# A change to a kernel

A Trainium2 kernel in Tile. Each change is traced through the code before it is run; then its result is given, and at the end why.

## The reference

~~~python
import math
import jax, jax.numpy as jnp
from jax import lax
import numpy as np
D_MODEL = 1024
BATCH = 1
SEQ = 2048
DEPTH = 1
MIX_WIDTH = D_MODEL
ATT_WIDTH = MIX_WIDTH // 2
POOL_WIDTH = MIX_WIDTH - ATT_WIDTH
HEAD_DIM = 64
N_Q_HEADS = ATT_WIDTH // HEAD_DIM
N_KV_HEADS = 2
Q_PER_KV = N_Q_HEADS // N_KV_HEADS
KV_WIDTH = N_KV_HEADS * HEAD_DIM
Q_BLOCK = 128
GRID_W = 64
AXIS_ROPE_DIM = HEAD_DIM // 2
ROPE_THETA = 10000.0
POOL_WINDOWS = (2, 4, 8, 16)
N_POOL_GROUPS = len(POOL_WINDOWS)
POOL_GROUP_DIM = POOL_WIDTH // N_POOL_GROUPS
IN_PROJ_WIDTH = ATT_WIDTH + 2 * KV_WIDTH + POOL_WIDTH
D_FF = 2816
CONV_W = 3
N_MOD = 6
EPS = 1e-6
kernel_name = "hybrid_gqa_pool_convffn_adaln_block"
def rmsnorm(x, g):
    xf = x.astype(jnp.float32)
    y = xf * lax.rsqrt(jnp.mean(xf * xf, axis=-1, keepdims=True) + EPS)
    return (y * g.astype(jnp.float32)).astype(x.dtype)
def axial_rope_tables(T):
    rows = T // GRID_W
    row = jnp.repeat(jnp.arange(rows), GRID_W).astype(jnp.float32)
    col = jnp.tile(jnp.arange(GRID_W), rows).astype(jnp.float32)
    inv = 1.0 / (ROPE_THETA ** (jnp.arange(0, AXIS_ROPE_DIM, 2, dtype=jnp.float32) / AXIS_ROPE_DIM))
    ang_r = row[:, None] * inv[None, :]
    ang_c = col[:, None] * inv[None, :]
    return jnp.cos(ang_r), jnp.sin(ang_r), jnp.cos(ang_c), jnp.sin(ang_c)
def rotate_chunk(u, cos, sin):
    half = AXIS_ROPE_DIM // 2
    u1, u2 = u[..., :half], u[..., half:]
    cos = cos[None, :, None, :]
    sin = sin[None, :, None, :]
    return jnp.concatenate([u1 * cos - u2 * sin, u2 * cos + u1 * sin], axis=-1)
def apply_axial_rope(u, tables):
    cr, sr, cc, sc = tables
    uf = u.astype(jnp.float32)
    out = jnp.concatenate([rotate_chunk(uf[..., :AXIS_ROPE_DIM], cr, sr),
                           rotate_chunk(uf[..., AXIS_ROPE_DIM:], cc, sc)], axis=-1)
    return out.astype(u.dtype)
def blocked_gqa(q, k, v):
    B, T = q.shape[0], q.shape[1]
    nb = T // Q_BLOCK
    q = q * jnp.asarray(1.0 / math.sqrt(HEAD_DIM), q.dtype)
    qb = q.reshape(B, nb, Q_BLOCK, N_KV_HEADS, Q_PER_KV, HEAD_DIM).transpose(1, 0, 2, 3, 4, 5)
    def one_block(qblk):
        s = jnp.einsum('bqkgd,bskd->bkgqs', qblk, k).astype(jnp.float32)
        p = jax.nn.softmax(s, axis=-1).astype(v.dtype)
        return jnp.einsum('bkgqs,bskd->bqkgd', p, v)
    o = lax.map(one_block, qb)
    return o.transpose(1, 0, 2, 3, 4, 5).reshape(B, T, N_Q_HEADS * HEAD_DIM)
def centred_mean_minus_self(u, w):
    B, T, C = u.shape
    uf = u.astype(jnp.float32)
    S = jnp.concatenate([jnp.zeros((B, 1, C), jnp.float32), jnp.cumsum(uf, axis=1)], axis=1)
    t = jnp.arange(T)
    lo = jnp.maximum(t - w // 2, 0)
    hi = jnp.minimum(t + w // 2 - 1, T - 1)
    win = S[:, hi + 1] - S[:, lo]
    cnt = (hi - lo + 1).astype(jnp.float32)[None, :, None]
    return (win / cnt - uf).astype(u.dtype)
def pool_mixer(u, w_pool, pool_scale):
    B, T, _ = u.shape
    ug = u.reshape(B, T, N_POOL_GROUPS, POOL_GROUP_DIM)
    pooled = jnp.stack([centred_mean_minus_self(ug[:, :, g], POOL_WINDOWS[g])
                        for g in range(N_POOL_GROUPS)], axis=2)
    mixed = jnp.einsum('btgc,gcd->btgd', pooled, w_pool)
    return mixed.reshape(B, T, POOL_WIDTH) * pool_scale
def conv_gated_ffn(h, w_up, conv_w, conv_b, w_down):
    u = h @ w_up
    up = jnp.pad(u, ((0, 0), (1, 1), (0, 0)))
    u = up[:, :-2] * conv_w[0] + up[:, 1:-1] * conv_w[1] + up[:, 2:] * conv_w[2] + conv_b
    gate, val = u[..., :D_FF], u[..., D_FF:]
    return (jax.nn.silu(gate) * val) @ w_down
def setup_inputs(seed: int = 0) -> dict:
    key = jax.random.key(seed)
    ks = jax.random.split(key, 16)
    f32 = jnp.float32
    nrm = lambda k, shape, s: jax.random.normal(k, shape, f32) * s
    return {
        "x": nrm(ks[0], (BATCH, SEQ, D_MODEL), 1.0),
        "c": nrm(ks[1], (BATCH, D_MODEL), 1.0),
        "w_ada": nrm(ks[2], (DEPTH, D_MODEL, N_MOD * D_MODEL), 0.5 * D_MODEL ** -0.5),
        "b_ada": nrm(ks[3], (DEPTH, N_MOD * D_MODEL), 0.01),
        "norm1_g": 1.0 + nrm(ks[4], (DEPTH, D_MODEL), 0.02),
        "w_in": nrm(ks[5], (DEPTH, D_MODEL, IN_PROJ_WIDTH), D_MODEL ** -0.5),
        "q_norm_g": 1.0 + nrm(ks[6], (DEPTH, HEAD_DIM), 0.02),
        "k_norm_g": 1.0 + nrm(ks[7], (DEPTH, HEAD_DIM), 0.02),
        "w_pool": nrm(ks[8], (DEPTH, N_POOL_GROUPS, POOL_GROUP_DIM, POOL_GROUP_DIM), POOL_GROUP_DIM ** -0.5),
        "pool_scale": 1.0 + nrm(ks[9], (DEPTH, POOL_WIDTH), 0.1),
        "w_out": nrm(ks[10], (DEPTH, MIX_WIDTH, D_MODEL), MIX_WIDTH ** -0.5),
        "norm2_g": 1.0 + nrm(ks[11], (DEPTH, D_MODEL), 0.02),
        "w_up": nrm(ks[12], (DEPTH, D_MODEL, 2 * D_FF), D_MODEL ** -0.5),
        "conv_w": nrm(ks[13], (DEPTH, CONV_W, 2 * D_FF), CONV_W ** -0.5),
        "conv_b": nrm(ks[14], (DEPTH, 2 * D_FF), 0.01),
        "w_down": nrm(ks[15], (DEPTH, D_FF, D_MODEL), D_FF ** -0.5),
    }
def reference(x, c, w_ada, b_ada, norm1_g, w_in, q_norm_g, k_norm_g, w_pool, pool_scale,
              w_out, norm2_g, w_up, conv_w, conv_b, w_down):
    B, T, D = x.shape
    tables = axial_rope_tables(T)
    c_act = jax.nn.silu(c)
    for l in range(DEPTH):
        mod = c_act @ w_ada[l] + b_ada[l]
        sh1, sc1, g1, sh2, sc2, g2 = [m[:, None, :] for m in jnp.split(mod, N_MOD, axis=-1)]
        h = rmsnorm(x, norm1_g[l]) * (1.0 + sc1) + sh1
        proj = h @ w_in[l]
        o0 = ATT_WIDTH
        o1 = o0 + KV_WIDTH
        o2 = o1 + KV_WIDTH
        q = proj[..., :o0].reshape(B, T, N_Q_HEADS, HEAD_DIM)
        k = proj[..., o0:o1].reshape(B, T, N_KV_HEADS, HEAD_DIM)
        v = proj[..., o1:o2].reshape(B, T, N_KV_HEADS, HEAD_DIM)
        u_pool = proj[..., o2:]
        q = apply_axial_rope(rmsnorm(q, q_norm_g[l]), tables)
        k = apply_axial_rope(rmsnorm(k, k_norm_g[l]), tables)
        att = blocked_gqa(q, k, v)
        pool = pool_mixer(u_pool, w_pool[l], pool_scale[l])
        mix = jnp.concatenate([att, pool], axis=-1) @ w_out[l]
        x = x + g1 * mix
        h2 = rmsnorm(x, norm2_g[l]) * (1.0 + sc2) + sh2
        x = x + g2 * conv_gated_ffn(h2, w_up[l], conv_w[l], conv_b[l], w_down[l])
    return x
_drawn_inputs = setup_inputs
def setup_inputs(seed=0):
    import zlib
    import numpy as np
    out = dict(_drawn_inputs(seed))
    spreads = {}
    factors = {'b_ada': 5.252,
     'norm1_g': 8.0,
     'q_norm_g': 8.0,
     'k_norm_g': 8.0,
     'pool_scale': 2.97,
     'norm2_g': 8.0,
     'conv_b': 34.441}
    for name, (base, spread) in spreads.items():
        noise = np.random.default_rng([zlib.crc32(name.encode()), seed]).standard_normal(out[name].shape)
        drawn = base * np.exp(spread * noise) if base else spread * noise
        out[name] = __import__('jax').numpy.asarray(drawn.astype(out[name].dtype))
    for name, factor in factors.items():
        out[name] = (out[name] * factor).astype(out[name].dtype)
    return out
~~~

## The kernel

This version passes the check below. Parts that the changes do not touch are left out, as marked.

~~~python
from contextlib import ExitStack
import numpy as np
import concourse.bass as bass
import concourse.tile as tile
from concourse import mybir
from concourse.masks import make_identity
from concourse._compat import with_exitstack
F32 = mybir.dt.float32
F32R = mybir.dt.float32r
AF = mybir.ActivationFunctionType
ALU = mybir.AluOpType
AX = mybir.AxisListType
PSUM = bass.MemoryType.PSUM
P = 128
T = 2048
D = 1024
KD = D // P
NH = 8
HD = 64
NKV = 2
NG = 4
D_FF = 2816
NF = D_FF // P
EPS = 1e-6
BT = 256
NB = T // BT
QC = 512
NC = T // QC
NKT = T // P
HT = 1024
SL = 342
def step(gen, n=1):
    for _ in range(n):
        try:
            next(gen)
        except StopIteration:
            return False
    return True
def drain(gen):
    for _ in gen:
        pass
@with_exitstack
def hybrid_block(ctx: ExitStack, tc: tile.TileContext, x, c, w_ada, b_ada, norm1_g, w_in,
# ... lines 44 to 46 left out
    V, S, G, PE, SP = nc.vector, nc.scalar, nc.gpsimd, nc.tensor, nc.sync
# ... lines 48 to 53 left out
    def rows(v):
        return v.rearrange("(a p) -> a p", p=P)
# ... lines 56 to 64 left out
    const = ctx.enter_context(tc.tile_pool(name="const", bufs=1))
    ident = const.tile([P, P], F32, name="ident")
    make_identity(nc, ident)
    identr = const.tile([P, P], F32R, name="identr")
    V.tensor_copy(out=identr, in_=ident)
    ones = const.tile([P, P], F32, name="ones")
    G.memset(ones, 1.0)
    onesz = const.tile([P, 192], F32, name="onesz")
    G.memset(onesz, 0.0)
    G.memset(onesz[:, 64:128], 1.0)
    onesr = const.tile([P, 192], F32R, name="onesr")
    V.tensor_copy(out=onesr, in_=onesz)
    mhalf = const.tile([P, 16], F32, name="mhalf")
    G.memset(mhalf, -0.5)
    cols = const.tile([P, 256], F32, name="cols")
    mod_c = const.tile([P, 4, KD], F32, name="mod_c")
    CC, CB, CN1, CN2, CPS, CCB, CW = 0, 8, 56, 64, 72, 76, 128
    def wcol(tap, j):
        n = tap * 44 + j
        return cols[:, CW + n:CW + n + 1] if n < 128 else cols[:, 120 + n - 128:121 + n - 128]
    def rstd_of(pool, ss, n, inv):
        r = pool.tile([P, n], F32, tag=f"rstd{n}", name="rstd", bufs=2)
        G.tensor_scalar(out=r, in0=ss, scalar1=inv, scalar2=EPS, op0=ALU.mult, op1=ALU.add)
        G.tensor_tensor(out=r, in0=r, in1=mhalf[:, 0:n], op=ALU.pow)
        return r
    with tc.tile_pool(name="p1", bufs=1) as p1, \
            tc.tile_pool(name="ps1", bufs=1, space=PSUM) as ps1:
        rows_a = p1.tile([P, P], F32, tag="rows", name="rows_a", bufs=2)
# ... lines 93 to 101 left out
        rows_b = p1.tile([P, P], F32, tag="rows", name="rows_b", bufs=2)
        SP.dma_start(out=rows_b, in_=cw[0:128])
        tp = ps1.tile([P, 512], F32, tag="tp", name="tpc", bufs=2)
        PE.transpose(out=tp[:, 0:128], in_=rows_a, identity=ident)
        PE.transpose(out=tp[:, 128:256], in_=rows_b, identity=ident)
        V.tensor_copy(out=cols, in_=tp[:, 0:256])
        cact = const.tile([P, KD], F32, name="cact")
        S.activation(out=cact, in_=cols[:, CC:CC + 8], func=AF.Silu)
        g10 = p1.tile([P, 10, HD], F32, name="g10")
        qkrow = p1.tile([1, 128], F32, name="qkrow")
        SP.dma_start(out=qkrow[:, 0:64], in_=q_norm_g.unsqueeze(0))
        SP.dma_start(out=qkrow[:, 64:128], in_=k_norm_g.unsqueeze(0))
        gq = ps1.tile([P, 512], F32, tag="tp", name="gq", bufs=2)
# ... lines 115 to 117 left out
        def big(tag):
            t = p1.tile([P, KD, BT], F32R, tag=tag, name=f"big_{tag}", bufs=2).bitcast(F32)
            t = t.rearrange("p k t -> p (k t)")
            return [t[:, 0:D], t[:, D:2 * D]]
        def small(tag, shape, dtype=F32R, bufs=1):
            t = p1.tile(shape, dtype, tag=tag, name=f"small_{tag}", bufs=bufs)
            if dtype is F32R:
                t = t.bitcast(F32)
            if len(shape) == 3:
                t = t.rearrange("p a b -> p (a b)")
            elif len(shape) == 4:
                t = t.rearrange("p a b c -> p (a b c)")
            return t[:, 0:D]
        def gen_acc(sec, acc, stage, ahead=2):
            was = []
            def load(k):
                if k < KD:
                    was.append(stage())
                    SP.dma_start(out=was[k], in_=w_ada[k * P:(k + 1) * P, sec * D:(sec + 1) * D])
# ... lines 137 to 148 left out
        def mod_col(sec, slot, acc):
            ps = ps1.tile([P, 512], F32, tag="pu", name=f"mc{sec}", bufs=2)
            for j in range(KD):
                PE.matmul(ps[:, j:j + 1], acc[:, j * P:(j + 1) * P], ones[:, 0:1], start=True, stop=True)
            V.tensor_tensor(out=mod_c[:, slot], in0=ps[:, 0:KD],
                            in1=cols[:, CB + 8 * sec:CB + 8 * sec + 8], op=ALU.add)
        def mod_scale(slot, cn):
            V.scalar_tensor_tensor(out=mod_c[:, slot], in0=mod_c[:, slot], scalar=1.0,
                                   in1=cols[:, cn:cn + 8], op0=ALU.add, op1=ALU.mult)
        def new_acc(sec):
            return p1.tile([P, D], F32, tag="macc", name=f"macc{sec}", bufs=1)
        def stage():
            return p1.tile([P, D], F32, tag="stage", name="stage", bufs=2)
        def gen_col(sec, slot, cn=None):
            acc = new_acc(sec)
            yield from gen_acc(sec, acc, stage)
            for _ in range(4):
                yield
            mod_col(sec, slot, acc)
            if cn is not None:
                mod_scale(slot, cn)
            yield
        def gen_row(sec, slot):
            acc = new_acc(sec)
            yield from gen_acc(sec, acc, stage)
            brow = stage()
            SP.dma_start(out=brow[0:1], in_=b_ada[sec * D:(sec + 1) * D].unsqueeze(0))
            for _ in range(4):
                yield
            for n in range(2):
                ps = ps1.tile([P, 512], F32, tag="pu", name=f"mr{sec}_{n}", bufs=2)
                PE.matmul(ps, ones, acc[:, n * 512:(n + 1) * 512], start=True, stop=False)
                PE.matmul(ps, ones[0:1, :], brow[0:1, n * 512:(n + 1) * 512], start=False, stop=True)
                V.tensor_copy(out=acc[:, n * 512:(n + 1) * 512], in_=ps)
                yield
            if slot == 1:
                SP.dma_start(out=g_scr, in_=acc)
                return
            wss = {}
            ks = (4, 5, 6, 7, 0, 1, 2, 3)
            for i, k in enumerate(ks):
                for k_ in ks[i:i + 2]:
                    if k_ not in wss:
                        wss[k_] = stage()
                        SP.dma_start(out=wss[k_], in_=w_out[k_ * P:(k_ + 1) * P])
                yield
                ws = wss[k]
                V.tensor_tensor(out=ws, in0=ws, in1=acc, op=ALU.mult)
                wh = p1.tile([P, D], F32R, tag="woh", name=f"woh{k}", bufs=1)
                S.copy(out=wh, in_=ws)
                V.tensor_tensor(out=ws, in0=ws, in1=wh.bitcast(F32), op=ALU.subtract)
                SP.dma_start(out=wo_scr[0, k * P:(k + 1) * P], in_=wh.bitcast(F32))
                SP.dma_start(out=wo_scr[1, k * P:(k + 1) * P], in_=ws)
                yield
        hts = {}
        def gen_h(b):
            xns = []
            for t in range(2):
                tok = b * BT + t * P
                xt = p1.tile([P, D], F32, tag="xt", name=f"xt{tok}", bufs=2)
                SP.dma_start(out=xt, in_=x[tok:tok + P])
                xn = p1.tile([P, D], F32, tag="xn", name=f"xn{tok}", bufs=2)
                ss = p1.tile([P, 1], F32, tag="ss", name=f"ss{tok}", bufs=2)
                S.activation(out=xn, in_=xt, func=AF.Square, accum_out=ss)
                r = rstd_of(p1, ss, 1, 1.0 / D)
                V.tensor_scalar(out=xn, in0=xt, scalar1=r, scalar2=None, op0=ALU.mult)
                xns.append(xn)
            yield
            h_hi = p1.tile([P, KD, BT], F32R, tag="h_hi", name=f"h_hi{b}", bufs=2)
            h_lo = p1.tile([P, KD, BT], F32R, tag="h_lo", name=f"h_lo{b}", bufs=2)
            hts[b] = (h_hi, h_lo)
            for kp in range(KD // 2):
                tp = ps1.tile([P, 2, BT], F32, tag="tp", name=f"tp{b}_{kp}", bufs=2)
                hf = p1.tile([P, 2, BT], F32, tag="hf", name=f"hf{b}_{kp}", bufs=2)
                for i in range(2):
                    k = 2 * kp + i
                    for t in range(2):
                        PE.transpose(out=tp[:, i, t * P:(t + 1) * P], in_=xns[t][:, k * P:(k + 1) * P],
                                     identity=ident)
                        yield
                for i in range(2):
                    k = 2 * kp + i
                    S.activation(out=hf[:, i], in_=tp[:, i], func=AF.Identity,
                                 scale=mod_c[:, 0, k:k + 1], bias=mod_c[:, 1, k:k + 1])
                V.tensor_copy(out=h_hi[:, 2 * kp:2 * kp + 2], in_=hf)
                V.tensor_tensor(out=h_lo[:, 2 * kp:2 * kp + 2], in0=hf,
                                in1=h_hi[:, 2 * kp:2 * kp + 2].bitcast(F32), op=ALU.subtract)
        h0 = gen_h(0)
        bufs_a = [stage(), stage()] + big("h_hi") + big("h_lo") + big("h_hi") + big("h_lo")
        acc_sc = small("woh", [P, D])
        acc_sh = new_acc(0)
        it = [0]
        def stage_a():
            it[0] += 1
            return bufs_a[(it[0] - 1) % len(bufs_a)]
        drain(gen_acc(1, acc_sc, stage_a, 8))
        step(h0)
        mod_col(1, 0, acc_sc)
        mod_scale(0, CN1)
        drain(gen_acc(0, acc_sh, stage_a, 8))
        mod_col(0, 1, acc_sh)
        wi_hi = p1.tile([P, KD, 1280], F32R, name="wi_hi")
        wi_lo = p1.tile([P, KD, 1280], F32R, name="wi_lo")
        bufs_w = [stage(), stage(), small("qst", [P, NH, P], F32), small("qhl", [P, NH, 2, HD]),
                  small("mst0", [P, NG, 264]), small("mst1", [P, NG, 264])]
        for n, c0 in enumerate((768, 896, 1024, 1152, 0, 128, 256, 384, 512, 640)):
            ws = bufs_w[n % len(bufs_w)].rearrange("p (k f) -> p k f", k=KD)
            cs = slice(c0, c0 + P)
            SP.dma_start(out=ws, in_=w_in[:, cs].rearrange("(k p) f -> p k f", p=P))
            S.copy(out=wi_hi[:, :, cs], in_=ws)
            V.tensor_tensor(out=wi_lo[:, :, cs], in0=ws, in1=wi_hi[:, :, cs].bitcast(F32), op=ALU.subtract)
            if n == 1:
                drain(h0)
        wp_hi = p1.tile([P, NG, P], F32R, name="wp_hi")
        wp_lo = p1.tile([P, NG, P], F32R, name="wp_lo")
        wps = stage()[:, 0:NG * P].rearrange("p (g d) -> p g d", g=NG)
        SP.dma_start(out=wps, in_=w_pool.rearrange("g c d -> c g d"))
        S.copy(out=wp_hi, in_=wps)
        V.tensor_tensor(out=wp_lo, in0=wps, in1=wp_hi.bitcast(F32), op=ALU.subtract)
        edge = p1.tile([P, NG, 16], F32, name="edge")
        for g in range(NG):
# ... lines 270 to 276 left out
        UW = BT + 24
        prev_u = [None] * NG
        def gen_u(b, us):
            h_hi, h_lo = hts[b]
            last = b == NB - 1
            for g in range(NG):
                u = p1.tile([P, UW], F32, tag=f"u{g}", name=f"u{b}_{g}", bufs=2)
                if b == 0:
                    G.memset(u[:, 0:16], 0.0)
                else:
                    G.tensor_copy(out=u[:, 0:16], in_=prev_u[g][:, BT:BT + 16])
                if last:
                    G.memset(u[:, BT + 16:BT + 24], 0.0)
                ps = ps1.tile([P, 512], F32, tag="pu", name=f"pu{b}_{g}", bufs=2)
                n = 0
                cs = slice(768 + g * P, 768 + (g + 1) * P)
                for k in range(KD):
                    for w_, h_ in ((wi_hi, h_hi), (wi_hi, h_lo), (wi_lo, h_hi)):
                        PE.matmul(ps[:, 0:BT], w_[:, k, cs], h_[:, k], start=n == 0, stop=n == 23)
                        n += 1
                        yield
                S.copy(out=u[:, 16:16 + BT], in_=ps[:, 0:BT])
                prev_u[g] = u
                us.append(u)
        def gen_qkv(b, t, later):
            h_hi, h_lo = hts[b]
            E = V if b == NB - 1 else G
            ts_ = slice(t * P, (t + 1) * P)
            tok = b * BT + t * P
            pa = ps1.tile([P, 512], F32, tag="pq", name=f"pa{tok}", bufs=3)
            pb = ps1.tile([P, 512], F32, tag="pq", name=f"pb{tok}", bufs=3)
            n = 0
            for k in range(KD):
                for h_, w_ in ((h_hi, wi_hi), (h_hi, wi_lo), (h_lo, wi_hi)):
                    PE.matmul(pa[:, 0:384], h_[:, k, ts_], w_[:, k, 0:384], start=n == 0, stop=n == 23)
                    PE.matmul(pb[:, 0:384], h_[:, k, ts_], w_[:, k, 384:768], start=n == 0, stop=n == 23)
                    n += 1
                    yield
            raw = p1.tile([P, 10, HD], F32, tag="raw", name=f"raw{tok}", bufs=1)
            rf = raw.rearrange("p h d -> p (h d)")
            S.copy(out=rf[:, 0:384], in_=pa[:, 0:384])
            S.copy(out=rf[:, 384:640], in_=pb[:, 0:256])
            vst = p1.tile([P, NKV, P], F32R, tag="vst", name=f"vst{tok}", bufs=2)
            for a in range(NKV):
                pv = pb[:, 256 + 64 * a:320 + 64 * a]
                vh = vst[:, a, 64 - 64 * a:128 - 64 * a]
                S.copy(out=vh, in_=pv)
                V.tensor_tensor(out=vst[:, a, 64 * a:64 * a + 64], in0=pv, in1=vh.bitcast(F32),
                                op=ALU.subtract)
            SP.dma_start(out=v_scr[tok:tok + P], in_=vst.bitcast(F32))
            cs_t = p1.tile([P, 2, HD], F32, tag="rope", name=f"rope{tok}", bufs=2)
            SP.dma_start(out=cs_t, in_=rope[tok:tok + P])
            t1 = p1.tile([P, 10, HD], F32, tag="t1", name=f"t1{tok}", bufs=1)
            E.tensor_tensor(out=t1, in0=raw, in1=raw, op=ALU.mult)
            V.tensor_tensor(out=raw, in0=raw, in1=g10, op=ALU.mult)
            ss = p1.tile([P, 10], F32, tag="ss10", name=f"ss10{tok}", bufs=2)
            V.tensor_reduce(out=ss, in_=t1, axis=AX.X, op=ALU.add)
            r = rstd_of(p1, ss, 10, 1.0 / HD)
            V.tensor_tensor(out=raw, in0=raw, in1=r.unsqueeze(2).broadcast_to([P, 10, HD]), op=ALU.mult)
            sn = cs_t[:, 1].rearrange("p (x y i) -> p x y i", x=2, y=2)
            for y in range(2):
                for ax in range(2):
                    o_ = t1.rearrange("p h (x y i) -> p h x y i", x=2, y=2)[:, :, ax, y]
                    i_ = raw.rearrange("p h (x y i) -> p h x y i", x=2, y=2)[:, :, ax, 1 - y]
                    E.tensor_tensor(out=o_, in0=i_, in1=sn[:, ax, y].unsqueeze(1).broadcast_to([P, 10, 16]),
                                    op=ALU.mult)
            E.tensor_tensor(out=raw, in0=raw, in1=cs_t[:, 0].unsqueeze(1).broadcast_to([P, 10, HD]),
                            op=ALU.mult)
            V.tensor_tensor(out=raw, in0=raw, in1=t1, op=ALU.add)
            qhl = p1.tile([P, NH, 2, HD], F32R, tag="qhl", name=f"qhl{tok}", bufs=1)
            V.tensor_copy(out=qhl[:, :, 0], in_=raw[:, 0:8])
            V.tensor_tensor(out=qhl[:, :, 1], in0=raw[:, 0:8], in1=qhl[:, :, 0].bitcast(F32),
                            op=ALU.subtract)
            khl = p1.tile([P, NKV, 4, HD], F32R, tag="khl", name=f"khl{tok}", bufs=1)
            for i in range(2):
                V.tensor_copy(out=khl[:, :, i], in_=raw[:, 8:10])
            V.tensor_tensor(out=khl[:, :, 2], in0=raw[:, 8:10], in1=khl[:, :, 0].bitcast(F32),
                            op=ALU.subtract)
            V.tensor_copy(out=khl[:, :, 3], in_=ones.rearrange("p (a d) -> p a d", a=2))
            later.append((tok, qhl, khl))
        def gen_tr(tok, qhl, khl):
            tr = ps1.tile([P, 4, P], F32R, tag="tr", name=f"trk{tok}", bufs=1)
            for a in range(NKV):
                for i in range(2):
                    PE.transpose(out=tr[:, 2 * i + a],
                                 in_=khl[:, a, 2 * i:2 * i + 2].rearrange("p a d -> p (a d)"),
                                 identity=identr)
                    yield
            kst = p1.tile([P, 2 * NKV, P], F32, tag="kst", name=f"kst{tok}", bufs=1)
            S.copy(out=kst, in_=tr.bitcast(F32))
            SP.dma_start(out=k_scr[:, :, :, tok:tok + P].rearrange("i a p t -> p (i a) t"), in_=kst)
            qst = p1.tile([P, NH, P], F32, tag="qst", name=f"qst{tok}", bufs=1)
            for hb in range(2):
                tr = ps1.tile([P, 4, P], F32R, tag="tr", name=f"tr{tok}_{hb}", bufs=1)
                for h in range(4):
                    PE.transpose(out=tr[:, h], in_=qhl[:, hb * 4 + h].rearrange("p a d -> p (a d)"),
                                 identity=identr)
                    yield
                S.copy(out=qst[:, hb * 4:hb * 4 + 4], in_=tr.bitcast(F32))
            SP.dma_start(out=q_scr[:, :, tok:tok + P].rearrange("h p t -> p h t"), in_=qst)
        def windows(b, us):
            last = b == NB - 1
            nout = BT + (8 if last else 0)
            L = 16 + BT + (8 if last else 0)
            res = []
            for g in range(NG):
                u = us[g]
                w = 2 << g
                src, n = u, L
                for lev in range(g + 1):
                    sh = 1 << lev
                    dst = p1.tile([P, UW], F32, tag=f"win{lev % 2}", name=f"win{b}_{g}_{lev}", bufs=1)
                    G.tensor_tensor(out=dst[:, 0:n - sh], in0=src[:, 0:n - sh], in1=src[:, sh:n], op=ALU.add)
                    src, n = dst, n - sh
                off = 8 - w // 2
                pf = p1.tile([P, 264], F32, tag="pf", name=f"pf{b}_{g}", bufs=1)
                V.scalar_tensor_tensor(out=pf[:, 0:nout], in0=src[:, off:off + nout], scalar=1.0 / w,
                                       in1=u[:, 8:8 + nout], op0=ALU.mult, op1=ALU.subtract)
                fix = []
                if b == 0:
                    fix.append((8, 0))
                if last:
                    fix.append((256, 8))
                for i0, e0 in fix:
                    V.tensor_tensor(out=pf[:, i0:i0 + 8], in0=src[:, off + i0:off + i0 + 8],
                                    in1=edge[:, g, e0:e0 + 8], op=ALU.mult)
                    V.tensor_tensor(out=pf[:, i0:i0 + 8], in0=pf[:, i0:i0 + 8],
                                    in1=u[:, 8 + i0:16 + i0], op=ALU.subtract)
                ph = p1.tile([P, 264], F32R, tag="ph", name=f"ph{b}_{g}", bufs=2)
                pl = p1.tile([P, 264], F32R, tag="pl", name=f"pl{b}_{g}", bufs=2)
                V.tensor_copy(out=ph[:, 0:nout], in_=pf[:, 0:nout])
                V.tensor_tensor(out=pl[:, 0:nout], in0=pf[:, 0:nout], in1=ph[:, 0:nout].bitcast(F32),
                                op=ALU.subtract)
                res.append((ph, pl))
                yield res
        def gen_mix(b, us):
            nout = BT + (8 if b == NB - 1 else 0)
            t0 = b * BT
            mst = [p1.tile([P, NG, 264], F32R, tag=f"mst{i}", name=f"mst{b}_{i}", bufs=1) for i in range(2)]
            wg = windows(b, us)
            res = next(wg)
            for _ in range(3):
                yield
            for g in range(NG):
                if g + 1 < NG:
                    next(wg)
                ph, pl = res[g]
                for _ in range(3):
                    yield
                ps = ps1.tile([P, 512], F32, tag="pu", name=f"pm{b}_{g}", bufs=2)
                for n, (w_, h_) in enumerate(((wp_hi, ph), (wp_hi, pl), (wp_lo, ph))):
                    PE.matmul(ps[:, 0:nout], w_[:, g], h_[:, 0:nout], start=n == 0, stop=n == 2)
                    yield
                sc = cols[:, CPS + g:CPS + g + 1]
                S.mul(out=mst[0][:, g, 0:nout], in_=ps[:, 0:nout], mul=sc)
                V.scalar_tensor_tensor(out=mst[1][:, g, 0:nout], in0=ps[:, 0:nout], scalar=sc,
                                       in1=mst[0][:, g, 0:nout].bitcast(F32), op0=ALU.mult, op1=ALU.subtract)
            i0 = 8 if b == 0 else 0
            for i in range(2):
                SP.dma_start(out=mix_scr[i, :, :, t0 - 8 + i0:t0 - 8 + nout].rearrange("g p t -> p g t"),
                             in_=mst[i][:, :, i0:nout].bitcast(F32))
        def chain(*gens):
            for g in gens:
                yield from g
        late = chain(gen_row(2, 0), gen_col(3, 2), gen_col(4, 3, CN2), gen_row(5, 1))
        old_tr, old_mix = [], None
        for b in range(NB):
            us, later = [], []
            last = b == NB - 1
            nxt = gen_h(b + 1) if not last else iter(())
            tr0 = gen_tr(*old_tr[0]) if old_tr else iter(())
            tr1 = gen_tr(*old_tr[1]) if old_tr else iter(())
            mix = gen_mix(*old_mix) if old_mix else iter(())
            parts = [gen_u(b, us), gen_qkv(b, 0, later), gen_qkv(b, 1, later)]
            if last:
                parts = parts[1:] + parts[:1]
                drain(tr0)
            n = 0
            for _ in chain(*parts):
                n += 1
                if n == 2:
                    step(nxt)
                if last:
                    if n >= 16 and n % 2 == 0:
                        step(tr1)
                    if n >= 10 and n % 2 == 0:
                        step(mix)
                    if n == 90:
                        drain(tr1)
                        drain(mix)
                        tr0 = gen_tr(*later[0])
                    if n > 90 and n % 4 == 0:
                        step(tr0)
                else:
                    if n >= 50 and n % 2 == 0:
                        step(tr0)
                    if n >= 64 and n % 3 == 0:
                        step(nxt)
                    if n == 92:
                        drain(tr0)
                    if n >= 112:
                        step(tr1)
                    if n >= 20 and n % 4 == 1:
                        step(mix)
                if n % 8 == 6:
                    step(late)
            drain(tr0)
            drain(nxt)
            drain(tr1)
            drain(mix)
            old_tr, old_mix = later, (b, us)
            hts.pop(b)
        drain(late)
        drain(gen_tr(*old_tr[1]))
        drain(gen_mix(*old_mix))
    ctx3 = ctx.enter_context(ExitStack())
    with tc.tile_pool(name="po", bufs=1, side="right", reuse_waits="tile") as po, \
            tc.tile_pool(name="ps2", bufs=1, space=PSUM, reuse_waits="tile") as ps2:
        ctx2 = ExitStack()
        px = ctx2.enter_context(tc.tile_pool(name="px", bufs=1, side="right", reuse_waits="tile"))
        p2 = ctx2.enter_context(tc.tile_pool(name="p2", bufs=1, reuse_waits="tile"))
        kA = p2.tile([P, NKV, T], F32R, name="kA")
        kB = p2.tile([P, NKV, T], F32R, name="kB")
        vt = p2.tile([P, NKT, 5 * HD], F32R, name="vt")
        wo_hi = po.tile([P, KD, D], F32R, name="wo_hi")
        wo_lo = po.tile([P, KD, D], F32R, name="wo_lo")
        def load_kv(a):
            for t0, t1 in ((0, T - BT), (T - BT, T)):
                for i, m in enumerate((kA, kB)):
                    G.dma_start(out=m[:, a, t0:t1], in_=k_scr[i, a, :, t0:t1])
            G.dma_start(out=vt[:, :, 192 * a:192 * a + P], in_=v_scr[:, a].rearrange("(n p) d -> p n d", p=P))
        def load_wo(k):
            for i, m in enumerate((wo_hi, wo_lo)):
                G.dma_start(out=m[:, k:k + 4],
                            in_=wo_scr[i, k * P:(k + 4) * P].rearrange("(k p) n -> p k n", p=P))
        V.tensor_copy(out=vt[:, :, 128:192], in_=ones[:, 0:64].unsqueeze(1).broadcast_to([P, NKT, 64]))
        units = [(c_, h) for c_ in range(NC) for h in range(NH)]
        NU = len(units)
        qtiles = {}
        def load_q(u):
            if u >= NU:
                return
            c_, h = units[u]
            qa = p2.tile([P, QC], F32R, tag="qa", name=f"qa{u}", bufs=3)
            qb = p2.tile([P, QC], F32R, tag="qb", name=f"qb{u}", bufs=3)
            cs = slice(c_ * QC, (c_ + 1) * QC)
            G.dma_start(out=qa, in_=q_scr[h, :, cs])
            G.dma_start(out=qb[0:64], in_=q_scr[h, 0:64, cs])
            qtiles[u] = (qa, qb)
        def gen_max(u):
# ... lines 527 to 529 left out
            mx = p2.tile([P, 4, 4], F32, tag="mx", name=f"mx{u}", bufs=2)
            for qt in range(4):
                for j in range(4):
                    ps = ps2.tile([P, 512], F32, tag="mx", name=f"pmx{u}_{qt}_{j}", bufs=2)
# ... lines 534 to 537 left out
            nm = p2.tile([P, 4], F32R, tag="nm", name=f"nm{u}", bufs=2)
            V.tensor_reduce(out=nm, in_=mx, axis=AX.X, op=ALU.max, negate=True)
            row = ps2.tile([P, 512], F32, tag="mx", name=f"row{u}", bufs=2)
            yield
            for qt in range(4):
                PE.matmul(row[0:1, qt * P:(qt + 1) * P], nm[:, qt:qt + 1], identr, start=True, stop=True)
            S.copy(out=qb[64:65, :], in_=row[0:1, :])
            yield
        att = {}
        open_units = {}
        ONE_PE = 2
        def gen_unit(u):
# ... lines 550 to 552 left out
            acc = p2.tile([P, QC], F32, tag="acc", name=f"acc{u}", bufs=1)
            A = ps2.tile([P, 512], F32, tag="A", name=f"A{u}", bufs=1)
            B = ps2.tile([P, 512], F32, tag="B", name=f"B{u}", bufs=1)
            o64 = slice(64 * a, 64 * a + P)
            pend = []
            first = []
            def pv(kt, ph, pl):
                PE.matmul(A, vt[:, kt, 192 * a:192 * a + P], ph, start=kt == 0, stop=kt == NKT - 1)
                PE.matmul(B, vt[:, kt, 64 + 64 * a:192 + 64 * a], pl, start=kt == 0, stop=False)
                if kt >= NKT - ONE_PE:
                    PE.matmul(B, onesr[:, o64], ph, start=False, stop=False)
            for kt in range(NKT):
                ks = slice(kt * P, (kt + 1) * P)
                s = ps2.tile([P, 512], F32, tag="S", name=f"S{u}_{kt}", bufs=3)
                PE.matmul(s, kA[:, a, ks], qa, start=True, stop=False)
                PE.matmul(s, kB[0:65, a, ks], qb[0:65], start=False, stop=True)
                ph = p2.tile([P, QC], F32R, tag="ph", name=f"ph{u}_{kt}", bufs=3)
                pl = p2.tile([P, QC], F32R, tag="pl", name=f"pl{u}_{kt}", bufs=3)
# ... lines 571 to 589 left out
            o1 = p2.tile([P, QC], F32, tag="o1", name=f"o1{u}", bufs=2)
            rb = p2.tile([P, QC], F32, tag="rb", name=f"rb{u}", bufs=1)
            rc = p2.tile([P, 4], F32, tag="rc", name=f"rc{u}", bufs=2)
# ... lines 593 to 603 left out
        def finish(u):
            c_, h = units[u]
            o1, rb, dr = open_units.pop(u)
            if h == 0:
                pool = po if c_ % 2 else px
                att[c_] = pool.tile([P, 4, QC], F32R, tag="atth", name=f"atth{c_}", bufs=1), \
                    pool.tile([P, 4, QC], F32R, tag="attl", name=f"attl{c_}", bufs=1)
            if h % 2 == 0:
                att["f"] = px.tile([P, QC], F32, tag="att", name=f"att{u}", bufs=1)
# ... lines 613 to 620 left out
        def gen_out(c_, half, wait=0):
            cs = slice(c_ * QC, (c_ + 1) * QC)
            if half == 1:
                src = []
                for i in range(2):
                    m = px.tile([P, NG, QC], F32R, tag=f"mix{i}", name=f"mix{i}_{c_}", bufs=1)
# ... lines 627 to 635 left out
            for t in range(4):
                tok = c_ * QC + t * P
                ts_ = slice(t * P, (t + 1) * P)
                for n in range(2):
                    ns = slice(n * 512, (n + 1) * 512)
                    x1 = po.tile([P, 512], F32, tag="x1", name=f"x1{tok}_{n}_{half}", bufs=2)
                    SP.dma_start(out=x1, in_=x[tok:tok + P, ns] if half == 1 else x1_scr[tok:tok + P, ns])
                    ps = ps2.tile([P, 512], F32, tag="misc", name=f"po{tok}_{n}_{half}", bufs=1)
# ... lines 644 to 651 left out
        def gen_ln2(t, x1, xn, hf, ptag, stat):
            tok = t * P
            SP.dma_start(out=x1, in_=x1_scr[tok:tok + P])
            ss = stat.tile([P, 1], F32, tag="ss2", name=f"ss2{tok}", bufs=2)
# ... lines 656 to 661 left out
            for q in range(2):
                tp = ps2.tile([P, 4, P], F32, tag=ptag, name=f"tp2{tok}_{q}", bufs=1 if ptag == "misc" else 3)
# ... lines 664 to 670 left out
        def ln2_early(t):
            xt = px.tile([P, NG, QC], F32R, tag="mix0", name=f"lx{t}", bufs=1)
            ht = px.tile([P, NG, QC], F32R, tag="mix1", name=f"lh{t}", bufs=1)
            xt = xt.bitcast(F32).rearrange("p g t -> p (g t)")
            ht = ht.bitcast(F32).rearrange("p g t -> p (g t)")
            yield from gen_ln2(t, xt[:, 0:D], xt[:, D:2 * D], ht[:, 0:D], "misc", p2)
# ... lines 677 to 717 left out
        pa = ctx3.enter_context(tc.tile_pool(name="pa", bufs=1, reuse_waits="tile"))
        PARTS = ((0, 768, 386), (768, 768, 386), (1536, 512, 258))
        OPS = ("b11", "t2", "b21", "t3", "t1", "t4", "b22")
        def raw4(name):
            return pa.tile([P, D], F32, tag="raw4", name=name, bufs=3)
        def raw2(name):
            return pa.tile([P, 512], F32, tag="raw2", name=name, bufs=3)
        def gen_ops(p, res):
            o0, no, N = PARTS[p]
            t = {}
            for nm in OPS:
                t[nm] = tuple(pa.tile([P, 4, 386], F32R, tag=f"{nm}{i}", name=f"{nm}{i}_{p}", bufs=1)
# ... lines 730 to 734 left out
            for k in range(4):
# ... lines 736 to 748 left out
                b11, b12, b21, b22 = hb[0][:, 0:N], hb[0][:, N:2 * N], hb[1][:, 0:N], hb[1][:, N:2 * N]
                def split(nm, src, eng):
                    h_, l_ = t[nm][0][:, k, 0:N], t[nm][1][:, k, 0:N]
                    if eng is S:
                        S.copy(out=h_, in_=src)
                    else:
                        V.tensor_copy(out=h_, in_=src)
                    V.tensor_tensor(out=l_, in0=src, in1=h_.bitcast(F32), op=ALU.subtract)
# ... lines 757 to 782 left out
    with tc.tile_pool(name="p3", bufs=1, reuse_waits="tile") as p3, \
            tc.tile_pool(name="ps3", bufs=1, space=PSUM, reuse_waits="tile") as ps3:
        SEQ = ("a11", "s2", "a12", "s3", "s1", "a22", "s4")
        def gen_w(p, j, res):
# ... lines 787 to 796 left out
            def split(nm, src):
                h_ = p3.tile([P, 4, P], F32R, tag="whi", name=f"wh_{nm}{p}_{j}", bufs=7)
                l_ = p3.tile([P, 4, P], F32R, tag="wlo", name=f"wl_{nm}{p}_{j}", bufs=7)
                hf, lf = h_.rearrange("p k f -> p (k f)"), l_.rearrange("p k f -> p (k f)")
                S.copy(out=hf, in_=src)
                eng = V if p == 2 and nm in ("s3", "s4") else G
                eng.tensor_tensor(out=lf, in0=src, in1=hf.bitcast(F32), op=ALU.subtract)
                w[nm] = (h_, l_)
# ... lines 805 to 825 left out
        def gen_wd(p, j, res):
            ws = p3.tile([P, D], F32, tag="wds", name=f"wds{p}_{j}", bufs=1)
# ... lines 828 to 830 left out
            for n in range(2):
                src = ws[:, n * 512:(n + 1) * 512]
                h_ = p3.tile([P, 512], F32R, tag="wdh", name=f"wdh{p}_{j}_{n}", bufs=3)
                l_ = p3.tile([P, 512], F32R, tag="wdl", name=f"wdl{p}_{j}_{n}", bufs=3)
# ... lines 835 to 840 left out
        def gen_up(p, j, wres, gres):
# ... lines 842 to 844 left out
            ug = p3.tile([P, 772], F32, tag="ug", name=f"ug{p}_{j}", bufs=1)
            uv = p3.tile([P, 772], F32, tag="uv", name=f"uv{p}_{j}", bufs=1)
            p1s = p3.tile([P, 386], F32, tag="p1s", name=f"p1s{p}_{j}", bufs=1)[:, 0:N]
            w1 = p3.tile([P, 386], F32, tag="w1", name=f"w1{p}_{j}", bufs=1)[:, 0:N]
            w7 = p3.tile([P, 386], F32, tag="w7", name=f"w7{p}_{j}", bufs=1)[:, 0:N]
            def bank(nm):
                return ps3.tile([P, 512], F32, tag="pp", name=f"pp{nm}{p}_{j}", bufs=5)[:, 0:N]
            def prod(ps, a, b):
                (ah, al), (bh, bl) = w[a], o[b]
                i = 0
                for k in range(4):
                    for l_, r_ in ((ah, bh), (ah, bl), (al, bh)):
                        PE.matmul(ps, l_[:, k], r_[:, k, 0:N], start=i == 0, stop=i == 11)
                        i += 1
                        yield
# ... lines 860 to 882 left out
            for gv, u in ((1, uv), (0, ug)):
                fj = gv * NF + j
                t_ = p3.tile([P, 768], F32, tag=f"ac{gv}", name=f"ac{gv}{p}_{j}", bufs=1)[:, 0:no]
# ... lines 886 to 895 left out
            gh = p3.tile([P, 768], F32R, tag="gh", name=f"gh{p}_{j}", bufs=2)[:, 0:no]
            gl = p3.tile([P, 768], F32R, tag="gl", name=f"gl{p}_{j}", bufs=2)[:, 0:no]
# ... lines 898 to 900 left out
        def gen_down(p, j, ys, gres, dres):
# ... lines 902 to 904 left out
            for n in range(2):
                ns = slice(n * 512, (n + 1) * 512)
                dh, dl = wd[n]
                for t in range(no // P):
                    ts_ = slice(t * P, (t + 1) * P)
                    ps = ps3.tile([P, 512], F32, tag="py", name=f"py{p}_{j}_{t}_{n}", bufs=3)
# ... lines 911 to 917 left out
        def finish_part(p, ys):
            o0, no, N = PARTS[p]
            gb = p3.tile([P, D], F32, tag="wds", name=f"gb{p}", bufs=1)
            SP.dma_start(out=gb, in_=g_scr)
            for t in range(no // P):
                tok = o0 + t * P
                xr = raw4(f"xr{p}_{t}")
                SP.dma_start(out=xr, in_=x1_scr[tok:tok + P])
                V.tensor_tensor(out=ys[t], in0=ys[t], in1=gb, op=ALU.mult)
                G.tensor_tensor(out=ys[t], in0=ys[t], in1=xr, op=ALU.add)
                SP.dma_start(out=out[tok:tok + P], in_=ys[t])
# ... lines 929 to 934 left out
        for idx, (p, j) in enumerate(seq):
            if j == 0:
                pys = ys
                ys = [p3.tile([P, D], F32, tag=f"y{t}", name=f"y{p}_{t}", bufs=1)
# ... lines 939 to 956 left out
            if j == 0 and p > 0:
                finish_part(p - 1, pys)
                ys = [p3.tile([P, D], F32, tag=f"y{t}", name=f"y{p}_{t}", bufs=1)
# ... lines 960 to 965 left out
_INS = ["x", "c", "w_ada", "b_ada", "norm1_g", "w_in", "q_norm_g", "k_norm_g", "w_pool", "pool_scale",
        "w_out", "norm2_g", "w_up", "conv_w", "conv_b", "w_down"]
def _rope_table():
    f32 = np.float32
    row = np.repeat(np.arange(T // 64), 64).astype(f32)
    col = np.tile(np.arange(64), T // 64).astype(f32)
# ... lines 972 to 982 left out
def kernel(**inputs):
# ... lines 984 to 987 left out
    for name in _INS:
        a = np.ascontiguousarray(inputs[name])
        arrays[f"in_{name}_dram"] = a
        args.append(nc.dram_tensor(f"in_{name}_dram", a.shape, mybir.dt.from_np(a.dtype),
# ... lines 992 to 994 left out
    args.append(nc.dram_tensor("in_rope_dram", tab.shape, F32, kind="ExternalInput").ap())
    args.append(nc.dram_tensor("out_0_dram", (1, T, D), F32, kind="ExternalOutput").ap())
# ... lines 997 to 1001 left out
~~~

## The check

Each version is built for the chip and then run in the instruction-level simulator with its race detector on. The run must end, and the outputs must be finite and agree with the reference within bounds. A version can fail by a data race, a semaphore race, a deadlock, NaN or inf, wrong values, a read of memory that it has not written, or a refusal by the build. The simulator fills memory that was never written with NaN and refuses most reads of bytes that still belong to an earlier tile. Tile gives a tile its slot at its first write; tiles of one tag take their slots in the order in which the code first writes them, while other ready work may be reordered; a deadlock over slots is found when the kernel is built. The race detector takes semaphore waits and drains, with what follows from them, as order. Queue order serves between TensorE's matmuls and transposes, except in the row-tile case below; on another engine it does not order a compute instruction's write after an earlier compute instruction's read, whatever the distance. It also counts as data races, when nothing orders them, two engines on one PSUM bank and 32-partition quadrant, reads included; two matmuls from different row tiles of one tiling mode into one bank and quadrant; and two Pool instructions in which different Q7 cores both read or both write the same 16 partitions, the cores being counted from each operand's start partition. A wait on an engine's compute instruction covers its earlier compute instructions. Most reads of SBUF or PSUM bytes last written under another tensor's name are refused, padding included.

## Change 1, to the kernel above

~~~diff
--- before.py
+++ after.py
@@ -230,7 +230,7 @@
                     k = 2 * kp + i
                     S.activation(out=hf[:, i], in_=tp[:, i], func=AF.Identity,
                                  scale=mod_c[:, 0, k:k + 1], bias=mod_c[:, 1, k:k + 1])
-                V.tensor_copy(out=h_hi[:, 2 * kp:2 * kp + 2], in_=hf)
+                S.copy(out=h_hi[:, 2 * kp:2 * kp + 2], in_=hf)
                 V.tensor_tensor(out=h_lo[:, 2 * kp:2 * kp + 2], in0=hf,
                                 in1=h_hi[:, 2 * kp:2 * kp + 2].bitcast(F32), op=ALU.subtract)
         h0 = gen_h(0)
@@ -298,9 +298,8 @@
                 S.copy(out=u[:, 16:16 + BT], in_=ps[:, 0:BT])
                 prev_u[g] = u
                 us.append(u)
-        def gen_qkv(b, t, later):
+        def gen_qkv(b, t, chains):
             h_hi, h_lo = hts[b]
-            E = V if b == NB - 1 else G
             ts_ = slice(t * P, (t + 1) * P)
             tok = b * BT + t * P
             pa = ps1.tile([P, 512], F32, tag="pq", name=f"pa{tok}", bufs=3)
@@ -312,7 +311,7 @@
                     PE.matmul(pb[:, 0:384], h_[:, k, ts_], w_[:, k, 384:768], start=n == 0, stop=n == 23)
                     n += 1
                     yield
-            raw = p1.tile([P, 10, HD], F32, tag="raw", name=f"raw{tok}", bufs=1)
+            raw = p1.tile([P, 10, HD], F32, tag="raw", name=f"raw{tok}", bufs=2)
             rf = raw.rearrange("p h d -> p (h d)")
             S.copy(out=rf[:, 0:384], in_=pa[:, 0:384])
             S.copy(out=rf[:, 384:640], in_=pb[:, 0:256])
@@ -326,13 +325,20 @@
             SP.dma_start(out=v_scr[tok:tok + P], in_=vst.bitcast(F32))
             cs_t = p1.tile([P, 2, HD], F32, tag="rope", name=f"rope{tok}", bufs=2)
             SP.dma_start(out=cs_t, in_=rope[tok:tok + P])
+            chains.append((b, tok, raw, cs_t))
+        def gen_rope(b, tok, raw, cs_t, res):
+            E = V if b == NB - 1 else G
             t1 = p1.tile([P, 10, HD], F32, tag="t1", name=f"t1{tok}", bufs=1)
-            E.tensor_tensor(out=t1, in0=raw, in1=raw, op=ALU.mult)
+            S.activation(out=t1, in_=raw, func=AF.Square)
             V.tensor_tensor(out=raw, in0=raw, in1=g10, op=ALU.mult)
+            yield
             ss = p1.tile([P, 10], F32, tag="ss10", name=f"ss10{tok}", bufs=2)
             V.tensor_reduce(out=ss, in_=t1, axis=AX.X, op=ALU.add)
             r = rstd_of(p1, ss, 10, 1.0 / HD)
+            yield
+            yield
             V.tensor_tensor(out=raw, in0=raw, in1=r.unsqueeze(2).broadcast_to([P, 10, HD]), op=ALU.mult)
+            yield
             sn = cs_t[:, 1].rearrange("p (x y i) -> p x y i", x=2, y=2)
             for y in range(2):
                 for ax in range(2):
@@ -342,18 +348,22 @@
                                     op=ALU.mult)
             E.tensor_tensor(out=raw, in0=raw, in1=cs_t[:, 0].unsqueeze(1).broadcast_to([P, 10, HD]),
                             op=ALU.mult)
+            yield
+            yield
             V.tensor_tensor(out=raw, in0=raw, in1=t1, op=ALU.add)
+            khl = p1.tile([P, NKV, 4, HD], F32R, tag="khl", name=f"khl{tok}", bufs=1)
+            for i in range(2):
+                S.copy(out=khl[:, :, i], in_=raw[:, 8:10])
+            V.tensor_tensor(out=khl[:, :, 2], in0=raw[:, 8:10], in1=khl[:, :, 0].bitcast(F32),
+                            op=ALU.subtract)
+            S.copy(out=khl[:, :, 3], in_=ones.rearrange("p (a d) -> p a d", a=2))
+            yield
             qhl = p1.tile([P, NH, 2, HD], F32R, tag="qhl", name=f"qhl{tok}", bufs=1)
-            V.tensor_copy(out=qhl[:, :, 0], in_=raw[:, 0:8])
+            S.copy(out=qhl[:, :, 0], in_=raw[:, 0:8])
             V.tensor_tensor(out=qhl[:, :, 1], in0=raw[:, 0:8], in1=qhl[:, :, 0].bitcast(F32),
                             op=ALU.subtract)
-            khl = p1.tile([P, NKV, 4, HD], F32R, tag="khl", name=f"khl{tok}", bufs=1)
-            for i in range(2):
-                V.tensor_copy(out=khl[:, :, i], in_=raw[:, 8:10])
-            V.tensor_tensor(out=khl[:, :, 2], in0=raw[:, 8:10], in1=khl[:, :, 0].bitcast(F32),
-                            op=ALU.subtract)
-            V.tensor_copy(out=khl[:, :, 3], in_=ones.rearrange("p (a d) -> p a d", a=2))
-            later.append((tok, qhl, khl))
+            res.append((tok, qhl, khl))
+            yield
         def gen_tr(tok, qhl, khl):
             tr = ps1.tile([P, 4, P], F32R, tag="tr", name=f"trk{tok}", bufs=1)
             for a in range(NKV):
@@ -386,7 +396,8 @@
                 for lev in range(g + 1):
                     sh = 1 << lev
                     dst = p1.tile([P, UW], F32, tag=f"win{lev % 2}", name=f"win{b}_{g}_{lev}", bufs=1)
-                    G.tensor_tensor(out=dst[:, 0:n - sh], in0=src[:, 0:n - sh], in1=src[:, sh:n], op=ALU.add)
+                    E = V if last else G
+                    E.tensor_tensor(out=dst[:, 0:n - sh], in0=src[:, 0:n - sh], in1=src[:, sh:n], op=ALU.add)
                     src, n = dst, n - sh
                 off = 8 - w // 2
                 pf = p1.tile([P, 264], F32, tag="pf", name=f"pf{b}_{g}", bufs=1)
@@ -404,7 +415,7 @@
                                     in1=u[:, 8 + i0:16 + i0], op=ALU.subtract)
                 ph = p1.tile([P, 264], F32R, tag="ph", name=f"ph{b}_{g}", bufs=2)
                 pl = p1.tile([P, 264], F32R, tag="pl", name=f"pl{b}_{g}", bufs=2)
-                V.tensor_copy(out=ph[:, 0:nout], in_=pf[:, 0:nout])
+                S.copy(out=ph[:, 0:nout], in_=pf[:, 0:nout])
                 V.tensor_tensor(out=pl[:, 0:nout], in0=pf[:, 0:nout], in1=ph[:, 0:nout].bitcast(F32),
                                 op=ALU.subtract)
                 res.append((ph, pl))
@@ -439,56 +450,54 @@
             for g in gens:
                 yield from g
         late = chain(gen_row(2, 0), gen_col(3, 2), gen_col(4, 3, CN2), gen_row(5, 1))
-        old_tr, old_mix = [], None
+        idle = iter(())
+        trs = []
+        ropes = []
+        mix = idle
         for b in range(NB):
-            us, later = [], []
+            us, chains = [], []
             last = b == NB - 1
-            nxt = gen_h(b + 1) if not last else iter(())
-            tr0 = gen_tr(*old_tr[0]) if old_tr else iter(())
-            tr1 = gen_tr(*old_tr[1]) if old_tr else iter(())
-            mix = gen_mix(*old_mix) if old_mix else iter(())
-            parts = [gen_u(b, us), gen_qkv(b, 0, later), gen_qkv(b, 1, later)]
+            nxt = gen_h(b + 1) if not last else idle
+            parts = [gen_u(b, us), gen_qkv(b, 0, chains), gen_qkv(b, 1, chains)]
             if last:
                 parts = parts[1:] + parts[:1]
-                drain(tr0)
+            w0 = 0 if last else 96
+            rope_g = ropes.pop(0) if ropes else idle
+            tr_g = idle
             n = 0
             for _ in chain(*parts):
                 n += 1
                 if n == 2:
                     step(nxt)
-                if last:
-                    if n >= 16 and n % 2 == 0:
-                        step(tr1)
-                    if n >= 10 and n % 2 == 0:
-                        step(mix)
-                    if n == 90:
-                        drain(tr1)
-                        drain(mix)
-                        tr0 = gen_tr(*later[0])
-                    if n > 90 and n % 4 == 0:
-                        step(tr0)
-                else:
-                    if n >= 50 and n % 2 == 0:
-                        step(tr0)
-                    if n >= 64 and n % 3 == 0:
-                        step(nxt)
-                    if n == 92:
-                        drain(tr0)
-                    if n >= 112:
-                        step(tr1)
-                    if n >= 20 and n % 4 == 1:
-                        step(mix)
+                if chains:
+                    ropes.append(gen_rope(*chains.pop(), trs))
+                slow = w0 <= n < w0 + 48
+                if n % (4 if slow else 9) == 0 and not step(rope_g) and ropes:
+                    rope_g = ropes.pop(0)
+                    step(rope_g)
+                if n % (2 if slow else 4) == 0 and not step(tr_g) and trs:
+                    tr_g = gen_tr(*trs.pop(0))
+                    step(tr_g)
+                if not last and n >= 64 and n % 3 == 0:
+                    step(nxt)
+                if n >= 12 and n % (2 if slow else 4) == 1:
+                    step(mix)
                 if n % 8 == 6:
                     step(late)
-            drain(tr0)
             drain(nxt)
-            drain(tr1)
             drain(mix)
-            old_tr, old_mix = later, (b, us)
+            drain(rope_g)
+            if last:
+                while ropes or trs:
+                    if trs:
+                        drain(gen_tr(*trs.pop(0)))
+                    if ropes:
+                        drain(ropes.pop(0))
+            drain(tr_g)
+            mix = gen_mix(b, us)
             hts.pop(b)
         drain(late)
-        drain(gen_tr(*old_tr[1]))
-        drain(gen_mix(*old_mix))
+        drain(mix)
     ctx3 = ctx.enter_context(ExitStack())
     with tc.tile_pool(name="po", bufs=1, side="right", reuse_waits="tile") as po, \
             tc.tile_pool(name="ps2", bufs=1, space=PSUM, reuse_waits="tile") as ps2:
~~~

### Trace

1. The diff, hunk by hunk.
 - `gen_h`: the `h_hi` rounding moves from V to S.
 - `gen_qkv`: takes `chains`; `E` goes; `raw` goes from bufs=1 to bufs=2; the function now ends in `chains.append((b, tok, raw, cs_t))`.
 - New `gen_rope`: the old tail with eight yields; the square goes to S as `AF.Square`; khl is built before qhl, with S copies; the result goes to `res`. Tags t1, ss10, rstd10, khl, qhl.
 - `windows`: the window adds use V in the last block; the `ph` copy moves to S.
 - Main loop: queues `ropes` and `trs`, a carried `mix`, new step counts, a new tail. PSUM tags tr and pu keep their bufs.

2. `gen_h`. `S.copy(out=h_hi[:, 2 * kp:2 * kp + 2], in_=hf)` reads F32 SBUF that S itself wrote, and writes an F32R tile. V then reads `h_hi` through a bitcast of the same tile. Tile tracks both dependencies and generates the waits. The kernel already uses `S.copy` into F32R for `wi_hi`, so the operand form is in use.

3. Does the second `raw` slot fit? Printed p1 bytes per partition:
 - rows 1024, g10 2560, qkrow 512, h_hi and h_lo 32768, stage 8192, macc 4096, woh 4096: 53248.
 - xt and xn 16384, hf 4096, wi 81920, wp 4096, edge 256: 160000.
 - u 8960, raw 5120, vst 2048, rope 1024, t1 2560, qhl 4096, khl 2048, kst 2048, qst 4096: 192000.
 - win 2240, pf 1056, ph and pl 4224, mst 8448: 207968.
 - ss, rstd1, ss10 and rstd10, padded to 32 bytes: 384, giving 208352. The const pool adds 4320: 212672.
 The Trainium skill gives about 208 KiB usable, that is about 212,800 bytes, so only somewhat over 100 bytes remain. Unprinted setup lines could add tiles, but none is visible. The printed lines fit.

4. PSUM. tp 2, pu 2, pq 3, tr 1 make 8 banks, as before. `gen_rope` reads only SBUF, among it raw, t1, g10, cs_t and ones. Its G operations therefore touch no PSUM. In the last block V replaces G on SBUF tiles, which is legal.

5. `gen_rope` on one token. S writes t1 from raw, and V multiplies raw by g10 after that read (a tracked WAR). V reduces t1, `rstd_of` gives r, V scales raw, E rewrites t1 as the rotated half, E multiplies raw by the cosine, and V adds. Every khl quarter 0..3 is written before `gen_tr` reads it; quarter 2 reads quarter 0, which S has written. qhl 0 precedes qhl 1. The contents are the same as before.

6. Could the single khl and qhl slots form a cycle? khl of a later token waits for the earlier token's transposes in `gen_tr`. Those need only khl, qhl, identr and the tr, kst and qst slots, none of which depends on the later rope. The third `raw` needs a slot that an earlier raw gives up, and the earlier raws' readers do not depend on the third raw. No cycle appears.

7. `gen_mix`. `mix = gen_mix(b, us)` is created at the end of block b, stepped in block b+1, and finished by `drain(mix)`. `us` then holds four tiles. The last one is drained after the loop. The shared `idle` is an exhausted iterator; `step` returns False on it and `drain` returns at once.

8. The hand-over of `chains`, b=0. `parts` is gen_u (4 groups of 24 yields, 96), gen_qkv t=0 (24) and gen_qkv t=1 (24), so the loop body runs 144 times.
 - At the request for n=121, gen_qkv t=0 resumes from its 24th yield, runs its tail, appends to `chains` and returns. `chain` goes on to t=1, whose first pair of matmuls yields. The body runs with n=121 and `if chains:` pops the entry into `ropes`.
 - n=124: `rope_g` is idle, so the rope is popped and takes its first step. Steps at 128, 132, 136, 140 and 144 (144 % 9 == 0) bring it to its sixth yield. `drain(rope_g)` finishes it, and `trs` gets token 0.

9. Who takes the entry of t=1? Its 24th yield gives n=144. The next request resumes it: it writes raw, vst and the v_scr store, executes `chains.append((b, tok, raw, cs_t))`, and returns. No yield follows that append, and no generator follows t=1 in `parts`. `chain` ends, so the `for` loop exits without running its body. The only consumer, `ropes.append(gen_rope(*chains.pop(), trs))`, is inside that body.

10. Do the lines after the loop rescue it? They are `drain(nxt)`, `drain(mix)`, `drain(rope_g)`, the `if last:` block, `drain(tr_g)`, `mix = gen_mix(b, us)` and `hts.pop(b)`. None reads `chains`. The next trip begins with `us, chains = [], []`, which drops the entry. `rope_g = ropes.pop(0) if ropes else idle` finds `ropes` empty.

11. Middle trip, b=3. `trs` holds token 512 (b=2, t=0), whose `gen_tr` starts at n=4. Token 640 has no `gen_rope`. At n=121 token 768 is taken; token 896 is lost in the same way.

12. Last trip, b=7. `parts[1:] + parts[:1]` puts gen_u last. The append of t=1 is followed by gen_u's first yield at n=49, and the body takes it. Both tokens 1792 and 1920 survive, and the `while ropes or trs` tail finishes what is left. The loss is confined to t=1 of b=0..6: tokens 128, 384, 640, 896, 1152, 1408 and 1664, each 128 long.

13. What follows from the loss? `k_scr[:, :, :, tok:tok + P]` and `q_scr[:, :, tok:tok + P]` are stored only in `gen_tr`, which runs only for entries of `trs`, and those come only from `gen_rope`. So k_scr columns 128..255 (and the other six ranges) are never written. `load_kv` executes `G.dma_start(out=m[:, a, t0:t1], in_=k_scr[i, a, :, t0:t1])` with t0=0 and t1=1792, covering all seven gaps. `load_q` with c_=0 reads q_scr columns 0..511, gaps included. These are reads of unwritten scratch, whose fill is NaN. The v_scr store stays in `gen_qkv`, so v is complete. The scratch declarations are left out, but no printed line writes these ranges otherwise.

14. Weighing. The dropped entries are certain on every schedule, because they are fixed while the program is traced. The tight SBUF total is only a possibility, and no cycle or race was found. The first wrong event is the load of never-written k_scr or q_scr bytes. The NaN fill could be reported as NaN instead, but the cause is a read of memory that nothing wrote. The forecast is a failure as a read of unwritten memory.

Verdict before the run: it reads memory that it has not written, or goes out of bounds (chance of passing: 4 in 100).

### Result

The version produced NaN or inf.

~~~text
NonfiniteError: q_scr_57 has 32768 nan elements, 50%
~~~

## Trying a fix

Steps 9 and 13 found it: the second token of blocks 0 to 6 is dropped. In `load_q` with `c_` 0, columns 128..255 and 384..511 are unwritten: 256 of 512, over 128 partitions the message's 32768 elements, 50%, of `q_scr_57`.

~~~diff
--- before.py
+++ after.py
@@ -488,4 +488,6 @@
             drain(mix)
             drain(rope_g)
+            if chains:
+                ropes.append(gen_rope(*chains.pop(), trs))
             if last:
                 while ropes or trs:
~~~

The leftover entry now enters `ropes` and runs in the next block. In middle blocks its `khl` comes at n=63, after the earlier `gen_tr` ends at n=52; its own `gen_tr` ends at n=108. In the last block these are n=28, 26 and 64, and `raw` never needs a third live slot. No tile is added, so space stays equal. A schedule fault hidden behind the NaN, or new contention from seven more chains, remains the smaller risk. Chance of passing: 88 in 100.

The patched version passed the check.

The run confirms that the added lines cure the fault: the leftover entry of `chains` now reaches `ropes`, and no part of the change is given up. It was not run on a chip. "`load_q` with `c_` 0" is one reading: the message names no chunk, and `c_` 1 and 2 have the same count of gaps. The slot schedule was tested only as a whole.

## Why change 1 failed

The deciding rule is the code's generator order: an append after a generator's last yield reaches a consumer in the loop body only if a later generator yields. The NaN fill is the simulator's. Before the change, `old_tr, old_mix = later, (b, us)` read the list after the loop. A chip would be harmed: seven token tiles get no normalised, rotated q and k, so attention would use leftover DRAM contents (not run).

The trace in hindsight. The cause was reached, and step 9 decided it: "No yield follows that append". Step 13 turned it into unwritten ranges, which the run's message bears out, though it rested on a left-out scratch declaration and left-out `load_q` calls. Step 14's ranking misses the report: "a failure as a read of unwritten memory"; the checker reported NaN, the alternative that the step named. The counts of steps 8 and 12 hold. The patched version settles the doubts about space (step 3) and slots (step 6): it keeps both `raw` slots and those tags, and it passed.

To carry over. When work is handed from a generator to a consumer inside the loop that drives it, check what the generator appends after its last yield when it is the last in the chain, and whether anything reads the list after the loop.
